# A change to a kernel

A Trainium2 kernel in raw Bass. Each change is traced through the code before it is run; then its result is given, and at the end why.

## The inputs

From the reference program:

~~~python
D_MODEL = 1024
BATCH = 1
SEQ = 2048
DEPTH = 1
CHUNK = 64
SSD_EXPAND = 2
SSD_INNER = SSD_EXPAND * D_MODEL
SSD_HEADDIM = 64
SSD_HEADS = SSD_INNER // SSD_HEADDIM
SSD_GROUPS = 4
SSD_STATE = 128
SSD_CONV = 4
SSD_CONV_DIM = SSD_INNER + 2 * SSD_GROUPS * SSD_STATE
DT_MIN = 0.001
DT_MAX = 0.1
SC_WIDTH = D_MODEL
SC_CONV = 3
N_BRANCHES = 2
_S0 = SSD_INNER
_S1 = _S0 + SSD_CONV_DIM
_S2 = _S1 + SSD_HEADS
_S3 = _S2 + SC_WIDTH
_S4 = _S3 + SC_WIDTH
_S5 = _S4 + SC_WIDTH
IN_DIM = _S5 + N_BRANCHES * D_MODEL
IN_SPLITS = (_S0, _S1, _S2, _S3, _S4, _S5)
N_EXPERTS = 32
TOP_K = 4
EXPERT_FF = D_MODEL
SWIGLU_LIMIT = 7.0
SWIGLU_ALPHA = 1.702
DN_ALPHA = (2.0 * DEPTH) ** 0.25
DN_BETA = (8.0 * DEPTH) ** -0.25
LN_EPS = 1e-5
RMS_EPS = 1e-5
N_ADA = 6
kernel_name = 'hybrid_ssd_shortconv_moe_deepnorm'
_drawn_inputs = setup_inputs
def setup_inputs(seed: int = 0) -> dict:
    key = jax.random.key(seed)
    ks = jax.random.split(key, 26)
    L, D = DEPTH, D_MODEL
    def nrm(k, shape, scale):
        return jax.random.normal(k, shape, jnp.float32) * scale
    dt0 = jnp.exp(jax.random.uniform(ks[7], (L, SSD_HEADS), jnp.float32,
                                     minval=math.log(DT_MIN), maxval=math.log(DT_MAX)))
    return {
        'x': nrm(ks[0], (BATCH, SEQ, D), 1.0),
        'c': nrm(ks[1], (BATCH, D), 1.0),
        'w_ada': nrm(ks[2], (L, D, N_ADA * D), D ** -0.5),
        'b_ada': nrm(ks[3], (L, N_ADA * D), 0.02),
        'w_in': nrm(ks[4], (L, D, IN_DIM), D ** -0.5),
        'conv_ssd_w': nrm(ks[5], (L, SSD_CONV, SSD_CONV_DIM), SSD_CONV ** -0.5),
        'conv_ssd_b': nrm(ks[6], (L, SSD_CONV_DIM), 0.02),
        'dt_bias': dt0 + jnp.log(-jnp.expm1(-dt0)),
        'a_log': jnp.log(jax.random.uniform(ks[8], (L, SSD_HEADS), jnp.float32, minval=1.0, maxval=16.0)),
        'd_skip': 1.0 + nrm(ks[9], (L, SSD_HEADS), 0.02),
        'ssd_norm_w': 1.0 + nrm(ks[10], (L, SSD_INNER), 0.02),
        'w_ssd_out': nrm(ks[11], (L, SSD_INNER, D), DN_BETA * SSD_INNER ** -0.5),
        'conv_short_w': nrm(ks[12], (L, SC_CONV, SC_WIDTH), SC_CONV ** -0.5),
        'w_short_out': nrm(ks[13], (L, SC_WIDTH, D), DN_BETA * SC_WIDTH ** -0.5),
        'b_gate': nrm(ks[14], (L, N_BRANCHES * D), 0.02),
        'w_o': nrm(ks[15], (L, D, D), DN_BETA * D ** -0.5),
        'ln1_g': 1.0 + nrm(ks[16], (L, D), 0.02),
        'ln1_b': nrm(ks[17], (L, D), 0.02),
        'w_router': nrm(ks[18], (L, D, N_EXPERTS), D ** -0.5),
        'b_router': nrm(ks[19], (L, N_EXPERTS), 0.01),
        'w_gu': nrm(ks[20], (L, N_EXPERTS, D, 2 * EXPERT_FF), D ** -0.5),
        'b_gu': nrm(ks[21], (L, N_EXPERTS, 2 * EXPERT_FF), 0.02),
        'w_down': nrm(ks[22], (L, N_EXPERTS, EXPERT_FF, D), DN_BETA * EXPERT_FF ** -0.5),
        'b_down': nrm(ks[23], (L, N_EXPERTS, D), 0.02),
        'ln2_g': 1.0 + nrm(ks[24], (L, D), 0.02),
        'ln2_b': nrm(ks[25], (L, D), 0.02),
    }
def setup_inputs(seed=0):
    import zlib
    import numpy as np
    out = dict(_drawn_inputs(seed))
    spreads = {}
    factors = {'conv_ssd_b': 8.0,
     'd_skip': 25.625,
     'ssd_norm_w': 24.592,
     'b_gate': 8.0,
     'b_router': 4.356,
     'b_gu': 8.0,
     'b_down': 8.0,
     'ln2_g': 8.285,
     'ln2_b': 8.033}
    for name, (base, spread) in spreads.items():
        noise = np.random.default_rng([zlib.crc32(name.encode()), seed]).standard_normal(out[name].shape)
        drawn = base * np.exp(spread * noise) if base else spread * noise
        out[name] = __import__('jax').numpy.asarray(drawn.astype(out[name].dtype))
    for name, factor in factors.items():
        out[name] = (out[name] * factor).astype(out[name].dtype)
    return out
~~~

## The kernel

This version passes the check below. Parts that the changes do not touch are left out, as marked.

~~~python
import math
from contextlib import ExitStack
import concourse.bass as bass
from concourse import mybir
F32 = mybir.dt.float32
F32R = mybir.dt.float32r
I32 = mybir.dt.int32
F16 = mybir.dt.float16
U32 = mybir.dt.uint32
ALU = mybir.AluOpType
ACT = mybir.ActivationFunctionType
AX = mybir.AxisListType
P = 128
D = 1024
SEQ = 2048
KD = D // P
TT = SEQ // P
INNER = 2 * D
HEADS = 32
HD = 64
GROUPS = 4
HG = HEADS // GROUPS
# ... lines 23 to 25 left out
EXPERTS = 32
TOPK = 4
# ... lines 28 to 39 left out
N_LATE = N_SC + N_GATE
ROW_XBC = 0
ROW_Z = ROW_XBC + N_XBC
# ... lines 43 to 50 stand in the diff
ADA_G1, ADA_SH2, ADA_SC2, ADA_G2 = range(4)
ADA_FIRST = 2 * D // BANK
PAD = 56
class Shared:
    pass
def wait(eng, sem, value):
    if isinstance(value, int) and value <= 0:
        return
    eng.wait_ge(sem, value)
def apart(eng, S):
    eng.sem_inc(S.passed, 1)
def pipeline(eng, n, unroll, stages):
# ... lines 63 to 66 left out
    def one(r):
        for s in range(unroll):
            for lag, fn in stages:
                q, slot = (s - lag) // unroll, (s - lag) % unroll
                if isinstance(r, int) and not 0 <= (r + q) * unroll + slot < n:
                    continue
                fn(r + q, slot)
# ... lines 74 to 85 left out
        self.eng, self.sem, self.n, self.k = eng, sem, 0, 0
# ... lines 87 to 95 left out
    def sb(name, shape, dt=F32):
        return ctx.enter_context(nc.sbuf_tensor(f"{phase}_{name}", shape, dt))
# ... lines 98 to 113 left out
        sb, ps = stack(ctx, nc, "mod")
# ... lines 115 to 117 left out
        self.psR = ps("row", [P, BANK])
# ... lines 119 to 140 left out
def project_bank(pe, S, w_hi, w_lo, h_hi, h_lo, b, ks=range(KD)):
# ... lines 142 to 146 left out
def front(nc, A, S, sem, sems, M, h_hi, h_lo):
    with ExitStack() as ctx:
        sb, ps = stack(ctx, nc, "nin")
        R = 4
# ... lines 151 to 158 left out
        w_in = sems("nin_w", NWA)
# ... lines 160 to 172 left out
        x_in = sems("nin_x", R)
# ... lines 174 to 181 left out
        with nc.Block() as block:
# ... lines 183 to 308 left out
            def _(act):
# ... lines 310 to 312 left out
                def modulate(t):
# ... lines 314 to 321 left out
                    act.copy(h_hi[:, :, t * P:(t + 1) * P], ht[t % 2][:]).then_inc(rounded, 1)
                def keep_heads(b):
# ... lines 324 to 326 left out
                    act.copy(M.heads[:, b * BANK:(b + 1) * BANK], M.psH[0:HEADS, :]).then_inc(M.heads_kept, 1)
# ... lines 328 to 330 left out
                for t in range(TT + 2):
# ... lines 332 to 335 left out
                    if t == 4:
                        act.wait_ge(S.dt_in, 48)
                        act.copy(M.dt_hi[:], S.dt_w).then_inc(dt_rounded, 1)
                        act.wait_ge(S.prj_in, 16)
                        act.copy(S.w_hi0[:], S.prj_w[:]).then_inc(S.w_rounded, 1)
# ... lines 341 to 347 left out
            def _(dve):
# ... lines 349 to 363 left out
                def low(t):
                    dve.wait_ge(rounded, t + 1)
                    cols = slice(t * P, (t + 1) * P)
                    dve.tensor_tensor(h_lo[:, :, cols], ht[t % 2][:], h_hi[:, :, cols].bitcast(F32),
                                      ALU.subtract).then_inc(split, 1)
# ... lines 369 to 384 left out
                for t in range(TT + 3):
# ... lines 386 to 391 left out
                    if t == 4:
                        dve.wait_ge(dt_rounded, 1)
                        dve.tensor_tensor(M.dt_lo[:], S.dt_w, M.dt_hi[:].bitcast(F32), ALU.subtract).then_inc(dt_split, 1)
                        dve.wait_ge(S.w_rounded, 1)
                        dve.tensor_tensor(S.w_lo0[:], S.prj_w[:], S.w_hi0[:].bitcast(F32), ALU.subtract).then_inc(S.w_split, 1)
# ... lines 397 to 401 left out
def decay(nc, A, S, sem, sems, M, h_hi, h_lo):
    with ExitStack() as ctx:
        sb, ps = stack(ctx, nc, "dec")
# ... lines 405 to 426 left out
        with nc.Block() as block:
            @block.tensor
            def _(pe):
                steps_of(pe, M, h_hi, h_lo, slice(SEQ - P, SEQ)).then_inc(heads_done, 1)
# ... lines 431 to 446 left out
            def _(act):
# ... lines 448 to 450 left out
                act.copy(acT[:, 3 * BANK:SEQ], M.psH[0:HEADS, :]).then_inc(heads_kept, 1)
# ... lines 452 to 457 left out
                for b in range(4):
                    act.wait_ge(turned, b + 1)
                    act.copy(acT[:, b * BANK:(b + 1) * BANK], psAT[b % 2][0:HEADS, :]).then_inc(copied, 1)
# ... lines 461 to 495 left out
def project(nc, A, S, sem, sems, h_hi, h_lo, first_psum, first_sbuf):
    with ExitStack() as ctx:
        sb, _ = stack(ctx, nc, "prj")
# ... lines 499 to 509 left out
        def round_w(act, n, s, free=None):
            act.wait_ge(w_in, 16 * n + 16)
            wait(act, *(free or (done, n - 1)))
            act.copy(w_hi[s][:], w[:]).then_inc(w_rounded, 1)
        def split_w(dve, n, s, free=None):
            dve.wait_ge(w_rounded, n + 1)
            wait(dve, *(free or (done, n - 1)))
            dve.tensor_tensor(w_lo[s][:], w[:], w_hi[s][:].bitcast(F32), ALU.subtract).then_inc(w_split, 1)
        whole_tiles(nc, A, S, sem, sems, h_hi, h_lo, w_hi, w_lo, gb, params, w_split, done, load_w, round_w, split_w)
        first_psum.close()
        first_sbuf.close()
        S.yo, S.late = S.kept("y", [P, 2, BANK]), S.kept("late", [P, 3, BANK])
        scan_tiles(nc, A, S, sem, sems, h_hi, h_lo, w_hi, w_lo, gb, w_split, done, load_w, round_w, split_w)
def whole_tiles(nc, A, S, sem, sems, h_hi, h_lo, w_hi, w_lo, gb, params, w_split, done, load_w, round_w, split_w):
    with ExitStack() as ctx:
        sb, ps = stack(ctx, nc, "prj")
# ... lines 526 to 533 left out
        stored = sems("prj_stored", 2)
# ... lines 535 to 556 left out
        with nc.Block() as block:
# ... lines 558 to 599 left out
            def _(act):
# ... lines 601 to 613 left out
                def z(n, i, s):
                    ahead(n, s)
                    act.wait_ge(stored[s], 8 * (Z_STORED + i - s))
                    if isinstance(i, int) and i == N_Z - 1:
                        for b in range(TB):
# ... lines 619 to 623 left out
                            act.dma_start(S.rows_d[(ROW_Z + i) * P:(ROW_Z + i + 1) * P, cols], ob[s][:, cols]).then_inc(last_stored, 16)
                        return
                    act.activation(ob[s][:], psP[s][:], ACT.Silu).then_inc(act_out, 1)
                def short(n, i, s, part):
                    ahead(n, part)
                    if part == 0:
                        act.wait_ge(drained, n)
                        act.copy(c_sb[:], psP[part][:]).then_inc(act_part, 1)
# ... lines 632 to 689 left out
            def _(pool):
                def store(m, s):
                    apart(pool, S)
                    pool.dma_start(S.rows_d[bass.ds(m * P, P), :], ob[s][:]).then_inc(stored[s], 16)
# ... lines 694 to 696 left out
                def z(n, i, s):
                    if isinstance(i, int) and i == N_Z - 1:
# ... lines 699 to 711 left out
def scan_tiles(nc, A, S, sem, sems, h_hi, h_lo, w_hi, w_lo, gb, w_split, done, load_w, round_w, split_w):
    with ExitStack() as ctx:
        sb, ps = stack(ctx, nc, "ssd")
        GT = HG * HD // P
        UNITS = GROUPS * TT
        TB = SEQ // BANK
        BANKS = N_LATE * TB
        STEPS = 3 * KD
        PER = BANKS * STEPS // UNITS
        HALF = PER // 2
        NOUT = 3
        NSUM = 3
        assert PER * UNITS == BANKS * STEPS
# ... lines 725 to 736 stand in the diff
        dsk = sb("d_skip", [P, INNER // P])
        psP = ps("p", [P, 2, BANK])
        psX = ps("x", [P, GT * P])
# ... lines 740 to 746 stand in the diff
                sem(f"ssd_{n}") for n in (
                    "d", "bank", "gate_kept", "q_kept", "turned", "x", "seg", "m", "ea", "b",
                    "l", "xdd", "cs", "xs", "y_done", "skipped", "decayed", "state", "y", "masked"))
        def place(u):
            return u // TT, u % TT
        def later(u):
            return u - u // TT
        def carried(u):
            return u + 1 - (u + 1) // TT
        def heads(t, u):
            g, c = place(u)
            return t[:, c * HEADS + g * HG:c * HEADS + (g + 1) * HG]
# ... lines 759 to 764 left out
        def bank_rows(B):
            n = B // TB
            row = ROW_Q + n // 3 if is_q(B) else ROW_GATE + n // 3 * 2 + n % 3
            return S.rows_d[row * P:(row + 1) * P, B % TB * BANK:(B % TB + 1) * BANK]
        def ended(u, early):
            return [B for B in range(BANKS) if (STEPS * (B + 1) - 1) // PER == u and ((STEPS * (B + 1) - 1) % PER < HALF) == early]
        def starts(u):
            return [n for n in range(1, N_LATE) if n * TB * STEPS // PER == u]
        with nc.Block() as block:
            @block.sync
            def _(sp):
                def load_x(u):
                    g, c = place(u)
# ... lines 778 to 782 left out
                    for dst, row in ((bT[s], ROW_XBC + N_Z + g), (cT[s], ROW_XBC + N_Z + GROUPS + g)):
                        sp.dma_start(dst[:], S.rows_d[row * P:(row + 1) * P, cols]).then_inc(xb_in[s], 16)
                    row = ROW_XBC + g * GT
                    sp.dma_start(xT[s][:], S.rows_d[row * P:(row + GT) * P, cols].rearrange("(a p) t -> p a t", p=P)).then_inc(xb_in[s], 16)
                def load_sums(u):
                    g, c = place(u)
                    first = (c * HEADS + g * HG) * P
                    wait(sp, y_done, u - NSUM + 1)
                    apart(sp, S)
                    sp.dma_start(cs[u % NSUM][:].rearrange("p h t -> p (h t)"),
# ... lines 793 to 802 stand in the diff
                    sp.dma_start(out[B % NOUT][:], bank_rows(B)).then_inc(v_in[B % NOUT], 16)
                load_sums(0)
                load_x(0)
                sp.dma_start(dsk[:], A["d_skipT"]).then_inc(d_in, 16)
                load_w(sp, N_WHOLE + 1)
# ... lines 808 to 814 stand in the diff
                    for B in ended(u + 1, True) + ended(u + 1, False):
                        if is_q(B):
# ... lines 817 to 822 stand in the diff
                apart(sp, S)
                for c, part in enumerate(S.brn_w):
                    sp.dma_start(part[:], A["w_branch_t"][0:P, c * KD * P:(c + 1) * KD * P].rearrange("p (k m) -> p k m", k=KD)
                                 ).then_inc(S.brn_w_in[c], 16)
            @block.tensor
            def _(pe):
# ... lines 829 to 842 left out
                    if i % STEPS == STEPS - 1:
                        ins.then_inc(bank_done, 1)
                def front(u):
# ... lines 846 to 852 stand in the diff
                    pe.transpose(psB[:, 0:P], bT[s][:], S.ident[:])
                    pe.matmul(psB[:, P:2 * P], bT[s][:], cT[s][:], start=True, stop=True).then_inc(turned, 1)
                def back(u):
                    s, (g, c) = u % 2, place(u)
# ... lines 857 to 859 left out
                    if c > 0:
                        pe.wait_ge(cs_ready, later(u))
                        pe.wait_ge(state_ready, carried(u - 1))
                    for h in range(HG):
                        rows, cols = slice(h % 2 * HD, (h % 2 + 1) * HD), slice(h // 2 * P, (h // 2 + 1) * P)
                        last = pe.matmul(psY[rows, cols], xd[s][:, h, :], m[s][:, h, :], start=True, stop=c == 0)
# ... lines 866 to 875 stand in the diff
                for u in range(UNITS + 1):
                    if u < UNITS:
                        front(u)
                    if u < UNITS:
# ... lines 880 to 883 left out
                    if 0 < u < UNITS:
# ... lines 885 to 887 left out
            def _(act):
                def decays(u):
                    s, r, (g, c) = u % 2, u % NSUM, place(u)
                    wait(act, y_done, u - 1)
                    act.wait_ge(sums_in[r], 16 * (u // NSUM + 1))
                    for h in range(HG):
                        col = c * HEADS + g * HG + h
                        last = act.activation(m[s][:, h, :], cs[r][:, h, :], ACT.Relu, scale=-1.0, bias=S.acum[:, col:col + 1])
                    last.then_inc(seg_ready, 1)
                    act.wait_ge(seg_ready, u + 1)
                    if c > 0:
                        act.activation(cs[r][:], cs[r][:], ACT.Exp).then_inc(ea_ready, 1)
# ... lines 900 to 907 stand in the diff
                    apart(act, S)
                    act.dma_start(S.y_d[g * GT * P:(g + 1) * GT * P, c * P:(c + 1) * P].rearrange("(a p) t -> p a t", p=P),
                                  yo[u % 2][:]).then_inc(y_out[u % 2], 16)
# ... lines 911 to 923 left out
                    act.dma_start(bank_rows(B), out[B % NOUT][:]).then_inc(bank_out[B % NOUT], 16)
                decays(0)
# ... lines 926 to 933 stand in the diff
                        round_w(act, N_WHOLE + 1, 1)
                    for n in starts(u - 1):
                        if n + 1 < N_LATE:
# ... lines 937 to 942 stand in the diff
                        keep_gate(B)
            @block.vector
            def _(dve):
                def front(u):
                    s = u % 2
                    dve.wait_ge(turned, u + 1)
# ... lines 949 to 955 stand in the diff
                    s = u % 2
                    dve.wait_ge(l_ready, u + 1)
                    dve.wait_ge(masked, u + 1)
                    dve.tensor_tensor(m[s][:], m[s][:], cbm[:].unsqueeze(1).to_broadcast([P, HG, P]), ALU.mult).then_inc(m_ready, 1)
                def back(u):
                    s, (g, c) = u % 2, place(u)
# ... lines 962 to 967 stand in the diff
                        dve.tensor_tensor(prev[:], prev[:], heads(S.chunk_decay, u).unsqueeze(2).to_broadcast([P, HG, HD]),
                                          ALU.mult).then_inc(decayed, 1)
# ... lines 970 to 977 stand in the diff
                        dve.wait_ge(v_in[B % NOUT], 16 * v_loads(B))
                        dve.tensor_tensor(out[B % NOUT][:], psP[:, B % 2, :], out[B % NOUT][:], ALU.mult).then_inc(q_kept, 1)
                for u in range(UNITS + 1):
                    if u < UNITS:
# ... lines 982 to 987 left out
                    for n in starts(u - 1):
                        if n + 1 < N_LATE:
# ... lines 990 to 995 stand in the diff
            def _(pool):
                pool.wait_ge(d_in, 16)
                for u in range(UNITS):
                    s, (g, c) = u % 2, place(u)
                    pool.wait_ge(xb_in[s], 48 * (u // 2 + 1))
                    if c > 0:
                        pool.wait_ge(ea_ready, later(u))
                        pool.tensor_tensor(cs[u % NSUM][:], cs[u % NSUM][:], cT[s][:].unsqueeze(1).to_broadcast([P, HG, P]), ALU.mult).then_inc(cs_ready, 1)
                    wait(pool, y_out[s], 16 * (u // 2))
                    pool.tensor_tensor(yo[s][:], xT[s][:], dsk[:, g * GT:(g + 1) * GT].unsqueeze(2).to_broadcast([P, GT, P]),
                                       ALU.mult).then_inc(xs_ready, 1)
                    if c < TT - 1:
# ... lines 1008 to 1014 stand in the diff
        KY, KQ = INNER // P, KD
        ITEMS = KY + KQ
        NU = D // P
        TB = SEQ // BANK
# ... lines 1019 to 1030 left out
        gates = [S.yo, S.late[:, 0:2, :]]
# ... lines 1032 to 1035 left out
        psB = [ps(f"b{i}", [P, BANK]) for i in range(2)]
        psQ = ps("squares", [P, BANK])
        raw_in, w_in, gates_in = sems("brn_raw", NRAW), S.brn_w_in, sems("brn_gates", 2)
# ... lines 1039 to 1043 left out
        def middle(eng, tb, fn):
# ... lines 1045 to 1050 left out
        with nc.Block() as block:
            @block.sync
            def _(sp):
# ... lines 1054 to 1060 left out
                def load_gates(u, n, s, tb):
                    wait(sp, combined, u - 1)
                    apart(sp, S)
                    for j, row in enumerate((ROW_GATE, ROW_GATE + NU)):
                        sp.dma_start(gates[s][:, j, :], S.rows_d[bass.ds((n + row) * P, P), tb * BANK:(tb + 1) * BANK]).then_inc(gates_in[s], 16)
# ... lines 1066 to 1125 left out
            def _(act):
                def round_w(u, n, s):
                    wait(act, unit_done, u - 1)
                    for c in range(W3):
                        act.wait_ge(w_in[c], 16 * u + 16)
                        act.copy(w_hi[s][:, c * KD:(c + 1) * KD, :], w[c][:]).then_inc(w_rounded, 1)
# ... lines 1132 to 1138 left out
                for tb in range(TB):
                    round_w(tb * NU, 0, 0)
                    for j in range(ITEMS):
# ... lines 1142 to 1150 left out
                        else:
                            act.copy(hi[:, j, :], raw[j % NRAW]).then_inc(rounded, 1)
# ... lines 1153 to 1167 left out
            def _(dve):
                def split_w(u, n, s):
                    for c in range(W3):
                        part = slice(c * KD, (c + 1) * KD)
                        dve.wait_ge(w_rounded, W3 * u + c + 1)
                        dve.tensor_tensor(w_lo[s][:, part, :], w[c][:], w_hi[s][:, part, :].bitcast(F32), ALU.subtract).then_inc(w_split, 1)
                def combine(u, n, s):
# ... lines 1175 to 1178 left out
                    dve.tensor_tensor(tb_[s][:], psB[s][:], gates[s][:, 1, :], ALU.mult).then_inc(part_b, 1)
# ... lines 1180 to 1193 left out
                def items(tb, js):
                    for j in js:
                        dve.wait_ge(rounded, tb * ITEMS + j + 1)
                        if j < KY:
                            dve.scalar_tensor_tensor(out=lo[:, j, :], in0=raw[j % NRAW], scalar=nw[:, j:j + 1],
                                                     in1=hi[:, j, :].bitcast(F32), op0=ALU.mult, op1=ALU.subtract).then_inc(low, 1)
                        else:
                            dve.tensor_tensor(lo[:, j, :], raw[j % NRAW], hi[:, j, :].bitcast(F32), ALU.subtract).then_inc(low, 1)
# ... lines 1202 to 1249 left out
def mix_out(nc, A, S, sem, sems):
    with ExitStack() as ctx:
        sb, ps = stack(ctx, nc, "mix")
# ... lines 1253 to 1262 left out
        R = 4
        C = 4
        def ring(name, shape, dt=F32):
            return [sb(f"{name}{i}", shape, dt) for i in range(R)]
# ... lines 1267 to 1284 left out
        x1_out, h_out = sems("mix_x1_out", R), sems("mix_h_out", R)
        x_in = sems("mix_x_in", R)
# ... lines 1287 to 1293 left out
        with nc.Block() as block:
            @block.sync
            def _(sp):
# ... lines 1297 to 1318 left out
                for t in range(2, TT):
                    if t == TT - BANK // P:
                        for part in S.mixin_out:
                            sp.wait_ge(part, 16 * (D // P * SEQ // BANK // 2 - 1))
# ... lines 1323 to 1328 left out
            def _(pool):
                pool.iota(iota_e[:], [[1, EXPERTS]], base=0, channel_multiplier=0, allow_small_or_imprecise_dtypes=True).then_inc(made, 1)
# ... lines 1331 to 1349 left out
            def _(act):
                def round_m(t):
                    act.wait_ge(t_in[t % 2], 16 * (t // 2 + 1))
                    wait(act, mixed, 2 * (t - 1))
                    act.copy(mt_hi[t % 2][:], mt[t % 2][:]).then_inc(m_rounded, 1)
# ... lines 1355 to 1360 left out
                def keep_h(t):
                    wait(act, routed, t - 1)
                    for half in range(2):
                        act.wait_ge(turned, 2 * t + half + 1)
                        act.copy(hT[t % 2][:, half * KH:(half + 1) * KH, :], psT[half][:]).then_inc(h_kept, 1)
# ... lines 1366 to 1445 left out
            def _(dve):
# ... lines 1447 to 1533 left out
                def weigh(t):
# ... lines 1535 to 1537 left out
                    dve.tensor_tensor(ranks[:], S.hot[:, t, :, :], psR[:, t * EXPERTS:(t + 1) * EXPERTS].unsqueeze(1).to_broadcast(
                        [P, TOPK, EXPERTS]), ALU.mult).then_inc(weighed, 1)
                def keep_rank(t):
                    dve.wait_ge(weighed, t + 1)
                    dve.tensor_reduce(S.rank[:, t * TOPK:(t + 1) * TOPK], ranks[:], AX.X, ALU.add).then_inc(rank_kept, 1)
                split_m(0)
                for k in range(KD):
                    dve.wait_ge(wo_rounded, k + 1)
                    dve.tensor_tensor(wo_lo[:, k, :], wo[k % NWO][:], wo_hi[:, k, :].bitcast(F32), ALU.subtract).then_inc(wo_split, 1)
                for t in range(TT + 4):
# ... lines 1548 to 1578 left out
                    if t == TT + 3:
                        dve.wait_ge(counted, 1)
                        dve.tensor_copy(S.count[:], psL[:, EXPERTS:2 * EXPERTS]).then_inc(counted, 1)
# ... lines 1582 to 1586 left out
def route(nc, A, S, sem, sems):
    with ExitStack() as ctx:
        sb, ps = stack(ctx, nc, "rt")
        E = EXPERTS
# ... lines 1591 to 1618 left out
        grown, masked = sb("grown", [P, TT, E]), sb("masked", [P, TT, E])
# ... lines 1620 to 1625 left out
        with nc.Block() as block:
            @block.gpsimd
            def _(pool):
# ... lines 1629 to 1631 left out
                pool.iota(col_of[:], [[1, MOE_COLS]], base=0, channel_multiplier=0, allow_small_or_imprecise_dtypes=True).then_inc(iotas, 1)
                pool.iota(spare[:], [[1, 1]], base=SEQ, channel_multiplier=1, allow_small_or_imprecise_dtypes=True).then_inc(iotas, 1)
            @block.tensor
            def _(pe):
                pe.wait_ge(owned, 1)
                pe.matmul(psE[:, 0:P], te_wide[:], S.ident[:], start=True, stop=True).then_inc(owners, 1)
                for j in range(J):
                    pe.wait_ge(token_picks, j // TOPK + 1)
# ... lines 1640 to 1664 left out
            def _(dve):
# ... lines 1666 to 1717 left out
                for g in range(G):
                    own = slice(g * W, (g + 1) * W)
                    dve.tensor_tensor(pick_flag[:, own, :], col_of[:].unsqueeze(1).to_broadcast([P, W, MOE_COLS]),
                                      slot_col[:, own].unsqueeze(2).to_broadcast([P, W, MOE_COLS]), ALU.is_equal).then_inc(flagged, 1)
# ... lines 1722 to 1750 left out
def experts(nc, A, S, sem, sems):
    with ExitStack() as ctx:
        sb, ps = stack(ctx, nc, "moe")
# ... lines 1754 to 1774 left out
        gu_in, dn_in = S.gu_in, sems("moe_dn_in", DL)
# ... lines 1776 to 1782 left out
        AHEAD = 3
        def tiles(eng, step):
            count = eng.value_load(S.tiles[0:1, 0:1], min_val=SEQ * TOPK // P, max_val=MOE_TILES)
            def at(r, lag, fn, *more):
                if isinstance(r, int) and r < lag:
                    return
                fn(r - lag, *more)
# ... lines 1790 to 1799 left out
        with nc.Block() as block:
# ... lines 1801 to 1841 left out
            def _(pe):
# ... lines 1843 to 1866 left out
                def down(i):
                    wait(pe, rows_kept, i)
                    pe.wait_ge(a_lo, i + 1)
                    for n in range(DN):
                        pe.wait_ge(dn_lo, DN * i + n + 1)
                        b = (GU + n) % NB
                        for j in range(2):
                            k = 2 * n + j
                            for m, (x, w) in enumerate(((aT_hi, w_hi), (aT_hi, w_lo), (aT_lo, w_hi))):
# ... lines 1876 to 1880 left out
                def step(at):
                    at(2, gate_up, range(0, 4))
                    at(3, turn_act)
                    at(2, gate_up, range(4, 8))
                    at(1, turn_h)
                    at(3, down)
                tiles(pe, step)
                last = end_tile(pe, 1)
                turn_act(last)
                down(last)
            @block.scalar
# ... lines 1892 to 1902 stand in the diff
                    if n % CHUNK == 0:
                        act.wait_ge(gu_in[n // CHUNK], 16 * (i + 1))
                    if n >= NB:
                        act.wait_ge(gu_used, GU * i + n - NB + 1)
                    elif isinstance(i, int) and i == 1:
                        act.wait_ge(gu_used, GU - NB + n + 1)
                    else:
                        wait(act, dn_used, DN * (i - 2) + n + 1)
                    act.copy(w_hi[n % NB][:], raw(w_gu, n)).then_inc(gu_hi, 1)
                def dn(i, units=range(DN), before=None):
                    for n in units:
# ... lines 1914 to 1919 left out
                        act.copy(w_hi[(GU + n) % NB][:], raw(w_dn, n)).then_inc(dn_hi, 1)
                def keep_act(i):
                    act.wait_ge(a_turned, i + 1)
                    wait(act, dn_used, DN * i)
                    act.copy(aT_hi[:], psT[:]).then_inc(a_hi, 1)
                def keep_h(i):
                    act.wait_ge(h_turned, i + 1)
                    wait(act, gu_used, GU * i)
                    act.copy(hT_hi[:], psT[:]).then_inc(h_hi, 1)
# ... lines 1929 to 1936 left out
                def step(at):
                    at(2, gu, range(0, 2))
                    at(3, sigmoid)
                    at(2, gu, range(2, 4))
                    at(4, keep_rows)
                    at(2, gu, range(4, 8))
                    at(3, keep_act)
                    at(3, dn)
                    at(1, gu_ahead)
                    at(1, keep_h)
# ... lines 1947 to 1953 left out
                keep_rows(last)
            @block.vector
# ... lines 1956 to 1968 stand in the diff
                def dn(i, units):
                    for n in units:
                        b = (GU + n) % NB
                        dve.wait_ge(dn_hi, DN * i + n + 1)
                        dve.tensor_tensor(w_lo[b][:], raw(w_dn, n), w_hi[b][:].bitcast(F32), ALU.subtract).then_inc(dn_lo, 1)
# ... lines 1974 to 1985 left out
                    dve.scalar_tensor_tensor(out=up[:], in0=gate[:], scalar=LIMIT, in1=up[:], op0=ALU.min, op1=ALU.mult).then_inc(gated, 1)
                def activate(i):
# ... lines 1988 to 1994 stand in the diff
                    dve.wait_ge(a_hi, i + 1)
                    dve.tensor_tensor(aT_lo[:], psT[:], aT_hi[:].bitcast(F32), ALU.subtract).then_inc(a_lo, 1)
                def step(at):
                    at(2, gu, range(0, 2))
                    at(3, activate)
# ... lines 2000 to 2008 stand in the diff
                last = end_tile(dve, 1)
                activate(last)
# ... lines 2011 to 2014 left out
            def _(sp):
                def fetch(i, loads):
# ... lines 2017 to 2020 left out
                    with sp.If(fresh > 0):
                        expert = sp.value_load(S.expert[0:1, bass.ds(i, 1)], min_val=0, max_val=EXPERTS - 1)
# ... lines 2023 to 2029 left out
                def fetch_gu(i):
                    if isinstance(i, int) and i == 0:
# ... lines 2032 to 2039 left out
                def step(at):
# ... lines 2041 to 2059 left out
def combine(nc, A, S, sem, sems, out):
    with ExitStack() as ctx:
        sb, ps = stack(ctx, nc, "fin")
        R = 6
        Y = 4
        B = 4
        def ring(name, n, shape, dt=F32):
            return [sb(f"{name}{i}", shape, dt) for i in range(n)]
        acc, yo = ring("acc", R, [P, D]), ring("y", Y, [P, D])
# ... lines 2069 to 2080 left out
        psB = [sums[:, i * D:(i + 1) * D] for i in range(B)]
# ... lines 2082 to 2085 left out
        row_in, stored = sems("fin_rows", R), sems("fin_stored", Y)
        with nc.Block() as block:
# ... lines 2088 to 2094 left out
            def _(sp):
# ... lines 2096 to 2099 left out
                for i in range(3):
                    sp.dma_start(b_dn[i * EXPERTS:(i + 1) * EXPERTS, :], A["b_down"]).then_inc(bdn_in, 16)
# ... lines 2102 to 2107 left out
            def _(pe):
# ... lines 2109 to 2113 left out
                for t in range(TT):
# ... lines 2115 to 2129 left out
                    for c in range(D // BANK):
                        cols = slice(c * BANK, (c + 1) * BANK)
                        pe.matmul(psB[t % B][:, cols], d_part[:, t * P:(t + 1) * P], b_part[:, cols], start=False, stop=True).then_inc(added, 1)
            @block.scalar
            def _(act):
# ... lines 2135 to 2137 left out
                def store(t):
                    act.wait_ge(ready, t + 1)
                    apart(act, S)
                    act.dma_start(out[t * P:(t + 1) * P, :], yo[t % Y][:]).then_inc(stored[t % Y], 16)
                act.wait_ge(turned, 1)
                act.copy(d_high[:], psT).then_inc(dense_high, 1)
                act.wait_ge(bdn_gated, 1)
                act.copy(b_high[:], b_dn[:]).then_inc(bdn_high, 1)
                act.wait_ge(dense_high, 1)
                act.copy(d_part[0:2 * EXPERTS, :], d_high[0:2 * EXPERTS, :].bitcast(F32)).then_inc(dense_ready, 1)
                act.wait_ge(bdn_high, 1)
                act.copy(b_part[0:EXPERTS, :], b_high[0:EXPERTS, :].bitcast(F32)).then_inc(bdn_ready, 1)
                act.copy(b_part[2 * EXPERTS:E3, :], b_high[2 * EXPERTS:E3, :].bitcast(F32)).then_inc(bdn_ready, 1)
# ... lines 2151 to 2158 left out
            def _(dve):
                def blend(t):
                    s = t % Y
                    for half in range(2):
                        dve.wait_ge(added, 2 * t + half + 1)
                        dve.bn_stats(st[s][:, half, :], psB[t % B][:, half * BANK:(half + 1) * BANK]).then_inc(halves, 1)
# ... lines 2165 to 2178 left out
                for i in range(3):
                    dve.tensor_copy(dense3[:, :, i, :], S.dense[:].rearrange("p (t e) -> p t e", e=EXPERTS)).then_inc(copied, 1)
# ... lines 2181 to 2186 left out
                dve.tensor_tensor(d_part[low, :], psT[low, :], d_high[low, :].bitcast(F32), ALU.subtract).then_inc(dense_ready, 1)
                dve.wait_ge(bdn_high, 1)
                dve.wait_ge(bdn_gated, 1)
                dve.tensor_tensor(b_part[mid, :], b_dn[mid, :], b_high[mid, :].bitcast(F32), ALU.subtract).then_inc(bdn_ready, 1)
# ... lines 2191 to 2195 left out
def build(nc, A, out):
    with ExitStack() as top:
        in_use = []
        def sem(name):
            in_use.append(nc.alloc_semaphore(name=name))
            return in_use[-1]
# ... lines 2202 to 2205 left out
        def sems(name, n):
            return [sem(f"{name}{i}") for i in range(n)]
        def dram(name, shape, dt=F32):
            return nc.dram_tensor(name, shape, dt).ap()
        S = Shared()
        S.passed = nc.alloc_semaphore(name="passed")
        S.ada_d = dram("ada_scratch", (1, 4 * D))
        S.rows_d = dram("rows_scratch", (N_ROWS * P, SEQ))
        S.sums_d = dram("sums_scratch", (1, TT * HEADS * P))
        S.y_d = dram("y_scratch", (INNER, SEQ))
        S.mixin_d = dram("mixin_scratch", (D, SEQ))
        S.x1_d = dram("x1_scratch", (SEQ, D))
        S.h2_d = dram("h2_scratch", (SEQ, D))
        S.b_gu_d = dram("b_gu_scratch", (EXPERTS, 2 * FF))
        S.sum_d = dram("sum_scratch", (SEQ + P, D))
        S.dense_d = dram("dense_scratch", (SEQ * EXPERTS, 1))
        sb, _ = stack(top, nc, "keep")
        S.ident = sb("ident", [P, P])
        S.tri = sb("tri", [P, P])
        S.ones = sb("ones", [P, P])
        S.eps = sb("eps", [P, 1])
        S.bank_stores, S.y_stores = N_LATE * SEQ // BANK // 3, GROUPS * TT // 2
        S.y_out, S.bank_out, S.brn_w_in = ([nc.alloc_semaphore(name=f"{name}{i}") for i in range(n)]
                                           for name, n in (("y_out", 2), ("bank_out", 3), ("brn_w", 3)))
# ... lines 2230 to 2233 left out
        S.prj_w = kept("w0", [P, KD, P])
        S.brn_w, S.w0 = [S.prj_w], []
# ... lines 2236 to 2238 left out
        S.w_hi0, S.w_lo0 = S.w0
        with ExitStack() as ctx:
# ... lines 2241 to 2247 left out
            with ExitStack() as hctx:
# ... lines 2249 to 2263 left out
                with ExitStack() as dctx:
                    M = Rows(dctx, nc, S, sem)
                    front(nc, A, S, sem, sems, M, h_hi, h_lo)
                    decay(nc, A, S, sem, sems, M, h_hi, h_lo)
                project(nc, A, S, sem, sems, h_hi, h_lo, first_psum, first_sbuf)
        release_semaphores()
        sb, _ = stack(top, nc, "keep")
        S.probs = sb("probs", [P, TT * TOPK])
        S.logits = sb("logits", [P, TT * EXPERTS])
        S.dense = S.logits
        S.slot_token = sb("slot_token", [P, MOE_COLS], I32)
        S.slot_home = sb("slot_home", [P, MOE_COLS], I32)
        S.slot_prob = sb("slot_prob", [P, MOE_COLS], I32)
        S.expert = sb("expert", [P, MOE_COLS], I32)
        S.fresh = sb("fresh", [P, MOE_COLS], I32)
        S.tiles = sb("tiles", [P, 3], I32)
        with ExitStack() as mctx:
            sb, _ = stack(mctx, nc, "mix")
            S.wo, S.m = [sb(f"wo{i}", [P, D]) for i in range(4)], [sb(f"m{i}", [P, KD, P]) for i in range(2)]
            S.ta, S.mixin_out = [sb(f"out{i}", [P, BANK]) for i in range(2)], sems("brn_stored", 2)
            S.last_out = sem("brn_last_stored")
            S.wo_in, S.m_in = sems("mix_wo", 4), sems("mix_in", 2)
            in_use.extend(S.y_out + S.bank_out + S.brn_w_in)
            branches(nc, A, S, sem, sems)
# ... lines 2288 to 2292 left out
            mix_out(nc, A, S, sem, sems)
        S.spent = in_use[:]
        in_use.clear()
        sb, _ = stack(top, nc, "keep")
        S.w_gu = [sb(f"w_gu{c}", [P, D * 2 * FF // GU_ROWS]) for c in range(GU_ROWS // P)]
        S.gu_in, S.x1_in = sems("gu_in", len(S.w_gu)), sems("x1_in", len(S.w_gu))
        S.b_gu, S.xs, S.rows, S.home_i = sb("b_gu", [P, 2 * FF]), sb("xs", [P, D]), sb("rows", [P, D]), sb("home_i", [P, 1], I32)
        S.dense_out, S.stored, S.last_in = sem("dense_out"), sem("moe_stored"), sem("last_in")
        S.rows_of = lambda t: S.w_gu[t // 4][:, t % 4 * D:(t % 4 + 1) * D]
        route(nc, A, S, sem, sems)
        routing.close()
        experts(nc, A, S, sem, sems)
        combine(nc, A, S, sem, sems, out)
# ... lines 2306 to 2367 left out
~~~

## The check

Each version is built for the chip and then run in the instruction-level simulator with its race detector on. The run must end, and the outputs must be finite and agree with the reference within bounds. A version can fail by a data race, a semaphore race, a deadlock, NaN or inf, wrong values, a read of memory that it has not written, or a refusal by the build. The simulator fills memory that was never written with NaN and refuses most reads of bytes that still belong to an earlier tile.

## Change 1, to the kernel above

~~~diff
--- before.py
+++ after.py
@@ -43,8 +43,8 @@
 ROW_Q = ROW_Z + N_Z
 ROW_GATE = ROW_Q + N_SC
 N_ROWS = ROW_GATE + N_GATE
-MOE_TILES = SEQ * TOPK // P + EXPERTS
-MOE_COLS = MOE_TILES + 4
+MOE_TILES = SEQ * TOPK // P + EXPERTS - 1
+MOE_COLS = MOE_TILES + 5
 GU_ROWS = D * 2 * FF // 4096
 DN_ROWS = FF * D // 4096
 SH1, SC1 = 0, KD
@@ -725,12 +725,14 @@
         def ring(name, n, shape, dt=F32):
             return [sb(f"{name}{i}", shape, dt) for i in range(n)]
         out = [S.late[:, i, :] for i in range(NOUT)]
-        xT, zT = ring("xT", 2, [P, GT, P]), ring("zT", 2, [P, GT, P])
+        xT, zT = ring("xT", 2, [P, GT, P]), sb("zT", [P, GT, P])
         bT, cT = ring("bT", 2, [P, P]), ring("cT", 2, [P, P])
         cs = ring("cs", NSUM, [P, HG, P])
         m = ring("m", 2, [P, HG, P])
-        xd, xdd = ring("xd", 2, [P, HG, HD]), sb("xdd", [P, HG, HD])
-        b_tok = ring("b", 2, [P, P])
+        xd, xdd_hi = ring("xd", 2, [P, HG, HD]), sb("xdd_hi", [P, HG, HD], F32R)
+        at = -(-nc.sbuf_base // 32) * 32
+        xdd, xdd_lo = sb("xdd", [P, HG, HD]), nc.alloc_sbuf_tensor_at("ssd_xdd_lo", [P, HG, HD], F32R, offset=at)
+        b_hi, b_lo = sb("b_hi", [P, P], F32R), sb("b_lo", [P, P], F32R)
         cbm = sb("cbm", [P, P])
         yo = [S.yo[:, i, :].rearrange("p (a t) -> p a t", a=GT) for i in range(2)]
         prev = sb("state", [P, HG, HD])
@@ -740,7 +742,8 @@
         psB = ps("b", [P, BANK])
         psY = ps("y", [P, GT * P])
         psS = ps("s", [P, HG * HD])
-        xb_in, z_in, sums_in = sems("ssd_xb_in", 2), sems("ssd_z_in", 2), sems("ssd_sums_in", NSUM)
+        xb_in, z_in, sums_in = sems("ssd_xb_in", 2), sem("ssd_z_in"), sems("ssd_sums_in", NSUM)
+        b_low, xdd_made, xdd_rounded = (sem(f"ssd_{n}") for n in ("b_low", "xdd_made", "xdd_rounded"))
         v_in, bank_out, y_out = sems("ssd_v_in", NOUT), S.bank_out, S.y_out
         d_in, bank_done, gate_kept, q_kept, turned, x_ready, seg_ready, m_ready, ea_ready, b_ready, \
             l_ready, xdd_ready, cs_ready, xs_ready, y_done, skipped, decayed, state_ready, y_ready, masked = (
@@ -793,10 +796,10 @@
                                  S.sums_d[0, first:first + HG * P].partition_broadcast(P)).then_inc(sums_in[u % NSUM], 16)
                 def load_z(u):
                     g, c = place(u)
-                    wait(sp, y_ready, u - 1)
+                    wait(sp, y_ready, u)
                     apart(sp, S)
                     row = ROW_Z + g * GT
-                    sp.dma_start(zT[u % 2][:], S.rows_d[row * P:(row + GT) * P, c * P:(c + 1) * P].rearrange("(a p) t -> p a t", p=P)).then_inc(z_in[u % 2], 16)
+                    sp.dma_start(zT[:], S.rows_d[row * P:(row + GT) * P, c * P:(c + 1) * P].rearrange("(a p) t -> p a t", p=P)).then_inc(z_in, 16)
                 def load_v(B):
                     wait(sp, bank_out[B % NOUT], 16 * (B // NOUT))
                     apart(sp, S)
@@ -808,7 +811,6 @@
                 load_sums(1)
                 load_x(1)
                 for u in range(UNITS):
-                    load_z(u)
                     for n in starts(u):
                         if n + 1 < N_LATE:
                             load_w(sp, N_WHOLE + n + 1)
@@ -817,6 +819,8 @@
                             load_v(B)
                     if u + 2 < UNITS:
                         load_x(u + 2)
+                    load_z(u)
+                    if u + 2 < UNITS:
                         load_sums(u + 2)
                 sp.wait_ge(bank_done, (N_LATE - 1) * TB)
                 sp.wait_ge(w_split, N_WHOLE + N_LATE)
@@ -846,7 +850,7 @@
                     s = u % 2
                     pe.wait_ge(xb_in[s], 48 * (u // 2 + 1))
                     wait(pe, x_ready, u)
-                    wait(pe, b_ready, u)
+                    wait(pe, b_low, u)
                     wait(pe, masked, u)
                     for a in range(GT):
                         pe.transpose(psX[:, a * P:(a + 1) * P], xT[s][:, a, :], S.ident[:])
@@ -866,10 +870,11 @@
                         if c > 0:
                             last = pe.matmul(psY[rows, cols], prev[:, h, :], cs[u % NSUM][:, h, :], start=False, stop=True)
                     if c < TT - 1:
-                        pe.wait_ge(b_ready, u + 1)
+                        pe.wait_ge(b_low, u + 1)
                         pe.wait_ge(xdd_ready, carried(u))
                         wait(pe, state_ready, carried(u - 1))
-                        last = pe.matmul(psS[:], b_tok[s][:], xdd[:].rearrange("p h d -> p (h d)"), start=True, stop=True)
+                        for n, (b, x) in enumerate(((b_hi, xdd_hi), (b_hi, xdd_lo), (b_lo, xdd_hi))):
+                            last = pe.matmul(psS[:], b[:], x[:].rearrange("p h d -> p (h d)"), start=n == 0, stop=n == 2)
                     last.then_inc(y_done, 1)
                 for i in range(HALF):
                     bank_step(i)
@@ -900,8 +905,13 @@
                     act.activation(m[s][:], m[s][:], ACT.Exp, scale=-1.0).then_inc(l_ready, 1)
                 def keep_b(u):
                     act.wait_ge(turned, u + 1)
-                    wait(act, y_done, u - 1)
-                    act.copy(b_tok[u % 2][:], psB[:, 0:P]).then_inc(b_ready, 1)
+                    wait(act, y_done, u)
+                    wait(act, b_low, u)
+                    act.copy(b_hi[:], psB[:, 0:P]).then_inc(b_ready, 1)
+                def round_xdd(u):
+                    if place(u)[1] < TT - 1:
+                        act.wait_ge(xdd_made, carried(u))
+                        act.copy(xdd_hi[:], xdd[:]).then_inc(xdd_rounded, 1)
                 def store_y(u):
                     g, c = place(u)
                     act.wait_ge(y_ready, u + 1)
@@ -926,8 +936,6 @@
                 for u in range(UNITS + 2):
                     if u > 1:
                         store_y(u - 2)
-                    if u < UNITS:
-                        keep_b(u)
                     for B in ended(u - 1, True) + ended(u - 1, False):
                         store_bank(B)
                     if u == 0:
@@ -937,6 +945,9 @@
                             round_w(act, N_WHOLE + n + 1, (n + 1) % 2, (bank_done, n * TB))
                     for B in ended(u, True):
                         keep_gate(B)
+                    if u < UNITS:
+                        keep_b(u)
+                        round_xdd(u)
                     if u + 1 < UNITS:
                         decays(u + 1)
                     for B in ended(u, False):
@@ -949,7 +960,6 @@
                     wait(dve, y_done, u - 1)
                     dve.tensor_tensor(xd[s][:], psX[:].rearrange("p (h d) -> p h d", h=HG),
                                       heads(S.dt, u).unsqueeze(2).to_broadcast([P, HG, HD]), ALU.mult).then_inc(x_ready, 1)
-                    dve.wait_ge(b_ready, u + 1)
                     wait(dve, m_ready, u)
                     dve.tensor_tensor(cbm[:], psB[:, P:2 * P], S.tri[:], ALU.mult).then_inc(masked, 1)
                 def decayed_scores(u):
@@ -962,6 +972,8 @@
                     dve.wait_ge(y_done, u + 1)
                     dve.wait_ge(xs_ready, u + 1)
                     dve.tensor_tensor(yo[s][:], psY[:].rearrange("p (a t) -> p a t", a=GT), yo[s][:], ALU.add).then_inc(skipped, 1)
+                    if u + 1 < UNITS:
+                        low_b(u + 1)
                     if c == 0:
                         dve.tensor_copy(prev[:], psS[:].rearrange("p (h d) -> p h d", h=HG)).then_inc(state_ready, 1)
                     elif c < TT - 1:
@@ -970,8 +982,15 @@
                         dve.wait_ge(decayed, u - g * 2)
                         dve.tensor_tensor(prev[:], psS[:].rearrange("p (h d) -> p h d", h=HG), prev[:], ALU.add).then_inc(state_ready, 1)
                     dve.wait_ge(skipped, u + 1)
-                    dve.wait_ge(z_in[s], 16 * (u // 2 + 1))
-                    dve.tensor_tensor(yo[s][:], yo[s][:], zT[s][:], ALU.mult).then_inc(y_ready, 1)
+                    dve.wait_ge(z_in, 16 * (u + 1))
+                    dve.tensor_tensor(yo[s][:], yo[s][:], zT[:], ALU.mult).then_inc(y_ready, 1)
+                def low_b(u):
+                    dve.wait_ge(b_ready, u + 1)
+                    dve.tensor_tensor(b_lo[:], psB[:, 0:P], b_hi[:].bitcast(F32), ALU.subtract).then_inc(b_low, 1)
+                def low_xdd(u):
+                    if place(u)[1] < TT - 1:
+                        dve.wait_ge(xdd_rounded, carried(u))
+                        dve.tensor_tensor(xdd_lo[:], xdd[:], xdd_hi[:].bitcast(F32), ALU.subtract).then_inc(xdd_ready, 1)
                 def keep_q(B):
                     if is_q(B):
                         dve.wait_ge(bank_done, B + 1)
@@ -990,6 +1009,10 @@
                             split_w(dve, N_WHOLE + n + 1, (n + 1) % 2, (bank_done, n * TB))
                     if u > 0:
                         back(u - 1)
+                    if u == 0:
+                        low_b(0)
+                    if u < UNITS:
+                        low_xdd(u)
                     for B in ended(u, False):
                         keep_q(B)
             @block.gpsimd
@@ -1008,7 +1031,7 @@
                         pool.wait_ge(x_ready, u + 1)
                         wait(pool, y_done, u)
                         pool.tensor_tensor(xdd[:], xd[s][:], heads(S.decay, u).unsqueeze(2).to_broadcast([P, HG, HD]),
-                                           ALU.mult).then_inc(xdd_ready, 1)
+                                           ALU.mult).then_inc(xdd_made, 1)
 def branches(nc, A, S, sem, sems):
     with ExitStack() as ctx:
         sb, ps = stack(ctx, nc, "brn")
@@ -1892,11 +1915,11 @@
             def _(act):
                 def gu(i, units):
                     for n in units:
-                        if isinstance(i, int) and i == 0 and n < AHEAD:
+                        if isinstance(i, int) and i < 2 and n < AHEAD:
                             continue
                         gu_unit(i, n)
                 def gu_ahead(i):
-                    if isinstance(i, int) and i == 0:
+                    if isinstance(i, int) and i < 2:
                         for n in range(AHEAD):
                             gu_unit(i, n)
                 def gu_unit(i, n):
@@ -1956,13 +1979,19 @@
             def _(dve):
                 def gu(i, units):
                     for n in units:
-                        if isinstance(i, int) and i == 0 and n < AHEAD:
+                        if isinstance(i, int) and i < 2 and n < AHEAD:
                             continue
                         gu_unit(i, n)
                 def gu_ahead(i):
                     if isinstance(i, int) and i == 0:
                         for n in range(AHEAD):
                             gu_unit(i, n)
+                def second(i, fn, *more):
+                    if isinstance(i, int) and i == 1:
+                        fn(i, *more)
+                def second_ahead(i, units):
+                    for n in units:
+                        gu_unit(i, n)
                 def gu_unit(i, n):
                     dve.wait_ge(gu_hi, GU * i + n + 1)
                     dve.tensor_tensor(w_lo[n % NB][:], raw(w_gu, n), w_hi[n % NB][:].bitcast(F32), ALU.subtract).then_inc(gu_lo, 1)
@@ -1988,7 +2017,9 @@
                     dve.wait_ge(sig_done, i + 1)
                     dve.wait_ge(gated, i + 1)
                     dve.scalar_tensor_tensor(out=up[:], in0=gate[:], scalar=SIG_AT_LIMIT, in1=up[:], op0=ALU.min, op1=ALU.mult).then_inc(act_ready, 1)
-                def low_h(i):
+                def low_h(i, early=False):
+                    if isinstance(i, int) and i == 1 and not early:
+                        return
                     dve.wait_ge(h_hi, i + 1)
                     dve.tensor_tensor(hT_lo[:], psT[:], hT_hi[:].bitcast(F32), ALU.subtract).then_inc(h_lo, 1)
                 def low_act(i):
@@ -2000,9 +2031,12 @@
                     at(2, gu, range(2, 8))
                     at(3, low_act)
                     at(3, dn, range(0, 3))
+                    at(1, second, second_ahead, range(0, 2))
                     at(2, add_bias)
+                    at(1, second, low_h, True)
                     at(3, dn, range(3, 4))
                     at(2, gate_up)
+                    at(1, second, second_ahead, range(2, AHEAD))
                     at(1, gu_ahead)
                     at(1, low_h)
                 tiles(dve, step)
~~~

### Trace

1. Hunks in order.
 - Constants: `MOE_TILES` 96 to 95, `MOE_COLS` stays 100.
 - Allocation: `zT` ring of 2 becomes one. `b_tok` ring becomes `b_hi`, `b_lo`. `xdd_hi` is new, and `xdd_lo` is placed at a computed offset.
 - Semaphores: `z_in` becomes one; `b_low`, `xdd_made`, `xdd_rounded` are new.
 - SP: `load_z` waits `y_ready, u` and moves after `load_x(u + 2)`.
 - PE: `front` waits `b_low`; `back` runs three matmuls into `psS`.
 - ACT: `keep_b` waits `y_done, u` and `b_low, u`, and moves later; `round_xdd` is new.
 - DVE: `front` loses `dve.wait_ge(b_ready, u + 1)`. `low_b` and `low_xdd` are new, and `z_in` counts change.
 - Pool: `xdd` increments `xdd_made`.
 - Experts ACT and DVE: tile 1's first three gate/up units are taken early, and `low_h(1)` moves forward.

2. Tile bound. There are 8192 picks over 32 experts, with each expert rounded up to 128. The sum is at most floor((8192 + 32·127)/128) = 95. `MOE_COLS` = 100 as before. Closed.

3. Allocation. `at` is `nc.sbuf_base` rounded up to 32, read after `xdd_hi` and before `sb("xdd", ...)`. The right-hand tuple runs left to right, so `xdd` takes that address and `xdd_lo` lies on top of it.
 Does that destroy data? Pool writes `xdd`, ACT reads it into `xdd_hi`, and DVE runs `tensor_tensor(xdd_lo[:], xdd[:], xdd_hi...)` after `xdd_rounded`. Each element is read before its own place is written, and `tensor_tensor` has no 2-port mode by the Trainium skill's VectorE page. Pool's next write has `wait(pool, y_done, u)`, after PE has read `xdd_lo`. The alias is ordered.
 Bytes per partition: `zT` gives back 2048, `xdd_hi` takes 2048, and the two `b` tiles replace two of 512. The net is zero.

4. PE operands. `b_hi` [128,128] and `xdd_hi` [128,512] are both F32R, each written through an F32R output. `psS` is 512 fp32, one bank. The flags are `start=n == 0`, `stop=n == 2`, one group, and `last` carries `y_done`. The sum covers hi·hi, hi·lo and lo·hi, and the missing lo·lo term is tiny. Legal and accurate.

5. `xdd` counts.
 - Unit 0: carried(0) = 1, so `xdd_made` 1, `xdd_rounded` 1, `xdd_ready` 1, and PE `back(0)` waits 1.
 - Unit 15 (c = 15) skips all four places.
 - Unit 16: carried = 17 − 1 = 16, after fifteen increments.
 Overwriting `xdd_hi` at u follows `xdd_made` of u, which follows `y_done` u. Closed.

6. `b` counts. ACT `keep_b(u)` overwrites `b_hi` after `y_done` ≥ u, so PE `back(u-1)` has read it, and after `b_low` ≥ u, so DVE has read it. `low_b(u)` runs inside `back(u - 1)` after `y_done` ≥ u, so `b_lo` is free. PE `front(u)` waits `b_low, u`, so both readers of the old `psB[:, 0:P]` are done, and `masked, u` covers the other half. Last trip: `low_b(u + 1)` is guarded by `u + 1 < UNITS`. Closed.

7. Is there a cycle?
 - u = 0: DVE `low_b(0)` waits `b_ready` 1, and ACT `keep_b(0)` needs only `turned` 1. `low_xdd(0)` needs `round_xdd(0)`, which needs Pool and `x_ready` 1 from `front(0)`.
 - u = 5: `low_b(5)` in `back(4)` needs `keep_b(5)`, which needs `y_done` 5. PE `back(4)` needs `b_low` 5 and `xdd_ready` 5, both from DVE's trip 4.
 - ACT's `decays(5)` ran in its trip 4.
 - With `PER` = 36 and `HALF` = 18, the early banks of u precede `back(u)`, so `keep_gate` ahead of `keep_b` adds no edge back.
 The omitted PE bank steps are not shown. No cycle appears in the printed lines.

8. `zT`. `load_z(u)` waits `y_ready` ≥ u, so the product of unit u−1 has read `zT`, and only one load is in flight. `dve.wait_ge(z_in, 16 * (u + 1))` matches it: 16 at u = 0, 1024 at u = 63. `load_sums(u + 2)` now stands behind `y_ready` u. `decays(u + 1)` uses sums loaded one SP trip earlier, so nothing circles. Closed.

9. The removed wait. DVE `front(u)` now has `dve.wait_ge(turned, u + 1)`, `wait(dve, y_done, u - 1)` and `wait(dve, m_ready, u)`. It then reads `psB[:, P:2 * P]` for `cbm`. ACT `keep_b(u)` waits `turned` u+1, `y_done` u and `b_low` u, then reads `psB[:, 0:P]`. `psB` is `ps("b", [P, BANK])`, one bank, and both reads cover all four quadrants.
 Does anything order them?
 - At u = 0 the ACT waits on 0 vanish. ACT has run `decays(0)` and the `round_w`; both engines start on `turned` 1.
 - ACT waits no `masked`. DVE waits no `b_ready` before `cbm`.
 - `ended(0, True)` is empty (bank 0 ends at step 23, past 18), so no `keep_gate` comes between.
 - At u = 5, `y_done` 5 comes from PE `back(4)`, which needs `m_ready` 5 from DVE's trip 4, not `masked` 6. `b_low` 5 is also trip 4. So ACT may read while DVE is at `cbm(5)`.
 Before the change, `dve.wait_ge(b_ready, u + 1)` put the DVE read after the ACT copy. `cbm` never needed the value of `b_tok`, so that wait's one visible effect was keeping the engines apart in the bank. The Trainium skill's PSUM page says two engines on one bank and quadrant raise a collision, ScalarE read with VectorE read included, even at disjoint columns. The fault stands: the order that kept the bank to one engine is gone.

10. Other uses of `psB`. `low_b` follows `b_ready`, so it is ordered after ACT's copy. `low_b` and `cbm` are both on DVE. PE's write is ordered by step 6. Only the pair of step 9 is loose.

11. Experts, trip r = 2. ACT does `gu(0)` units 3..7, then `gu_ahead(1)` units 0..2, waiting `gu_used` ≥ GU − NB + n + 1 from tile 0, then `keep_h(1)`. DVE does units 3..7 of tile 0, then units 0 and 1 of tile 1, `add_bias(0)`, `low_h(1, True)`, `gate_up(0)` and unit 2. At r = 3 both engines skip n < 3 for i = 1. `low_h(1)` without `early` returns, so `h_lo` gets exactly one increment. `gu_hi` counts 9, 10, 11 stay in order. `keep_h(1)` waits `gu_used` GU, so `hT_lo` is free.
 Is i = 1 a plain int at r = 3? The printed `elif isinstance(i, int) and i == 1` already relies on that for `gu`.
 Can DVE stand at tile 1's unit 0 before `add_bias(0)` while SP's fetch of tile 1 waits on it? The lines of `fetch_gu` are left out, so this is undecided.

12. Weighing. Sizes, counts, the alias and the single `zT` all hold. The one open pair is ACT `keep_b(u)` against DVE `cbm(u)` on `psB`, met first at u = 0, with no semaphore between them on any trip. Both are reads, so values in the simulator would stay right, and failure depends on the detector treating two readers of a bank as a conflict, as the chip does. The hidden fetch order is a smaller risk. The forecast is a PSUM bank conflict, with real doubt because it is read against read.

Verdict before the run: it fails with a data race (chance of passing: 44 in 100).

### Result

The version failed with a data race.

~~~text
PsumBankConflict: PSUM bank conflict (core 0): Activation READ(ssd_ps_b) and the earlier DVE READ(ssd_ps_b) both use PSUM bank 3, partitions 0-31, and nothing orders them: the earlier instruction is DVE instruction #280 and engine Activation is only synchronized with DVE instructions through #278.
Prior Instruction I-10313 : DVE TensorTensor out=[dt.float32@ssd_cbm_set:[[128, 128], [1, 128]]] in=[dt.float32@ssd_ps_b_set+128:[[512, 128], [1, 128]], dt.float32@keep_tri_set:[[128, 128], [1, 128]]] op=AluOpType.mult  update:S[ssd_masked]++1
Current Instruction I-8386 : ACT TensorCopy wait:S[ssd_turned]>=1 out=[dt.float32r@ssd_b_hi_set:[[128, 128], [1, 128]]] in=[dt.float32@ssd_ps_b_set:[[512, 128], [1, 128]]]  update:S[ssd_b]++1
~~~

## Trying a fix

Step 9 found this: DVE #280 is the `cbm` product, I-8386 is `keep_b`'s copy, sharing bank 3 unordered. `keep_b(u)` must wait for `masked` u+1. Restoring DVE's `b_ready` wait would tie `front(u)` to `y_done` u, likely circular through left-out bank steps and `keep_q`.

~~~diff
--- before.py
+++ after.py
@@ -908,4 +908,5 @@
                     wait(act, y_done, u)
                     wait(act, b_low, u)
+                    act.wait_ge(masked, u + 1)
                     act.copy(b_hi[:], psB[:, 0:P]).then_inc(b_ready, 1)
                 def round_xdd(u):
~~~

`masked` u+1 is raised by the `cbm` product itself, so ACT's copy follows that read; `low_b(u)` follows `b_ready`, and `front(u + 1)` on PE follows `b_low`. DVE's `front(u)` needs only `turned` u+1, `y_done` u-1 and its own earlier trip, so no new cycle appears. The next `masked` increment follows DVE's own wait for this one. The left-out `fetch_gu` order in `experts` remains the main risk. Chance of passing: 80 in 100.

The patched version passed the check.

The run confirms that `act.wait_ge(masked, u + 1)` orders the two reads of `psB` and that the simulator's run ends; the patched version was not run on a chip. It cures the fault. `keep_b`'s copy now starts after the `cbm` product, and so also after the `xd` product that DVE runs before it; the two reads of `psB` have to be kept apart in any case. That restoring the `b_ready` wait would be circular was guessed from left-out lines and not run. No other printed place shows this slip.

## Why change 1 failed

Two engines that access one PSUM bank and quadrant need an order between them, two reads at disjoint columns included. This is from the Trainium skill's PSUM page, and the checker applies it too. Before the change, `dve.wait_ge(b_ready, u + 1)` held the `cbm` read behind ACT's copy. That page measured `PSUM_COLLISION` (status 1004) and wrong read data on trn2, so a chip whose reads overlap is harmed.

The trace in hindsight. Step 9 decided it and holds, with step 10, which cleared the other uses of `psB`. Recounted: 12256 / 128 floors to 95; `PER` is 36 and `HALF` 18; bank 0 ends at step 23; `z_in` reaches 1024; the third experts trip gives `gu_hi` 9 to 11.

The result settles step 12's doubt whether the checker objects to two reads. Step 11 left open whether the fetch of tile 1 can stall DVE, since `fetch_gu` is left out; the patched version keeps that code and its run ended, so no deadlock arises there in the simulator. The same pass agrees with the overlaid `xdd_lo` of step 3, though no run tested that hunk alone. Step 7 rested partly on left-out PE bank steps.

To carry over. When a wait is removed because its value is not needed, check whether it also kept two engines apart in one PSUM bank and quadrant. Reads of disjoint columns there by ScalarE and VectorE still need an order, and the first trip, where waits on 0 vanish, shows the gap most plainly.
